# A change to a kernel

A Trainium2 kernel in Tile. Each change is traced through the code before it is run; then its result is given, and at the end why.

## The inputs

From the reference program:

~~~python
D_MODEL = 1024
BATCH = 1
SEQ = 512
DEPTH = 2
N_EVEN = (DEPTH + 1) // 2
N_ODD = DEPTH // 2
NORM_EPS = 1e-6
SSD_HEAD_DIM = 64
SSD_HEADS = 16
SSD_GROUPS = 2
SSD_HEADS_PER_GROUP = SSD_HEADS // SSD_GROUPS
SSD_STATE = 128
SSD_CHUNK = 128
CONV_WIDTH = 4
D_SSM = SSD_HEADS * SSD_HEAD_DIM
CONV_DIM = D_SSM + 2 * SSD_GROUPS * SSD_STATE
GLA_HEADS = 4
GLA_KEY_DIM = D_MODEL // 2
GLA_VAL_DIM = D_MODEL
GLA_HEAD_K = GLA_KEY_DIM // GLA_HEADS
GLA_HEAD_V = GLA_VAL_DIM // GLA_HEADS
GLA_GATE_RANK = 16
GLA_GATE_NORM = 16.0
GLA_CHUNK = 64
IN_SIZES = (D_SSM, CONV_DIM, SSD_HEADS, GLA_KEY_DIM, GLA_KEY_DIM, GLA_VAL_DIM, GLA_VAL_DIM, GLA_GATE_RANK)
IN_COLS = sum(IN_SIZES)
MIX_WIDTH = D_SSM + GLA_VAL_DIM
MLA_HEADS = 16
MLA_NOPE = 64
MLA_ROPE = 32
MLA_V = 64
MLA_Q_RANK = 384
MLA_KV_RANK = 256
ROPE_THETA = 10000.0
ATTN_BLOCK = 128
FFN_HIDDEN = -(-(8 * D_MODEL) // (3 * 256)) * 256
kernel_name = 'hybrid_ssd_gla_mla_trunk'
~~~

The reference program's inputs, by name, type and shape:

~~~text
x: float32 [1, 512, 1024]
mix_norm_even: float32 [1, 1024]
w_in_even: float32 [1, 1024, 5664]
conv_w: float32 [1, 4, 1536]
conv_b: float32 [1, 1536]
dt_bias: float32 [1, 16]
a_log: float32 [1, 16]
d_skip: float32 [1, 16]
ssd_norm: float32 [1, 1024]
gla_gk_w2: float32 [1, 16, 512]
gla_gk_b: float32 [1, 512]
gla_norm: float32 [1, 256]
w_out_even: float32 [1, 2048, 1024]
mix_norm_odd: float32 [1, 1024]
w_dqkv: float32 [1, 1024, 672]
q_lora_norm: float32 [1, 384]
w_uq: float32 [1, 384, 1536]
kv_lora_norm: float32 [1, 256]
w_ukv: float32 [1, 256, 2048]
q_nope_norm: float32 [1, 64]
q_rope_norm: float32 [1, 32]
k_nope_norm: float32 [1, 64]
k_rope_norm: float32 [1, 32]
w_o_mla: float32 [1, 1024, 1024]
ffn_norm: float32 [2, 1024]
w_gate: float32 [2, 1024, 2816]
w_up: float32 [2, 1024, 2816]
w_down: float32 [2, 2816, 1024]
~~~

## The kernel

This version passes the check below. Parts that the changes do not touch are left out, as marked.

~~~python
from contextlib import ExitStack
import concourse.bass as bass
import concourse.tile as tile
from concourse import mybir
from concourse.masks import make_identity
from concourse._compat import with_exitstack
F32 = mybir.dt.float32
F32R = mybir.dt.float32r
I32 = mybir.dt.int32
AF = mybir.ActivationFunctionType
ALU = mybir.AluOpType
AX = mybir.AxisListType
PSUM = bass.MemoryType.PSUM
DRAM = bass.MemoryType.DRAM
P = 128
T = 512
D = 1024
KD = 8
HID = 2816
KH = HID // P
EPS = 1e-6
AHEAD = 200
PV = {}
_n = 0
for _name, _cols in (
    ("n_even", 8), ("n_odd", 8), ("n_ffn", 16), ("ssd_norm", 8), ("gla_norm", 2),
    ("conv_w", 48), ("conv_b", 12), ("d_skip", 8), ("gk_b", 4), ("q_lora", 3),
    ("kv_lora", 2), ("q_gain", 1), ("k_gain", 1),
):
    PV[_name] = _n
    _n += _cols
NPV = _n
@with_exitstack
def kernel_body(ctx: ExitStack, tc: tile.TileContext, A, yT, stop=99):
    nc = tc.nc
    V, S, G, E = nc.vector, nc.scalar, nc.gpsimd, nc.tensor
    const = ctx.enter_context(tc.tile_pool(name="const", bufs=1))
    res = ctx.enter_context(tc.tile_pool(name="res", bufs=1))
    wp = ctx.enter_context(tc.tile_pool(name="wp", bufs=3))
    pacc = ctx.enter_context(tc.tile_pool(name="pacc", bufs=5, space=PSUM))
    paux = ctx.enter_context(tc.tile_pool(name="paux", bufs=3, space=PSUM))
    dpool = ctx.enter_context(tc.tile_pool(name="dpool", bufs=1, space=DRAM))
    cnt = [0]
    def nm(s):
        cnt[0] += 1
        return f"{s}_{cnt[0]}"
    def acc():
        return pacc.tile([P, T], F32, tag="acc", name=nm("acc"))
    def aux():
        return paux.tile([P, T], F32, tag="aux", name=nm("aux"))
    X = []
    for c in range(KD):
        t = res.tile([P, T], F32, tag=f"x{c}", name=f"x{c}")
        nc.sync.dma_start(t, A["xT"][c * P:(c + 1) * P, :])
        X.append(t)
    pv = const.tile([P, NPV], F32, name="pv")
    nc.scalar.dma_start(pv, A["pv"])
    def col(name, i=0, lo=0, hi=P):
        j = PV[name] + i
        return pv[lo:hi, j:j + 1]
    ident = const.tile([P, P], F32, name="ident")
    make_identity(nc, ident)
    ones = const.tile([P, 32], F32, name="ones")
    G.memset(ones, 1.0)
    sel = const.tile([P, 4, P], F32, name="sel")
# ... lines 66 to 68 left out
    tri = const.tile([P, P], F32, name="tri")
# ... lines 70 to 72 left out
    tri_i = const.tile([P, P], I32, name="tri_i")
# ... lines 74 to 76 left out
    def split(raw_ap, th, tl, bufs, pool):
        hi = pool.tile([P, T], F32R, tag=th, name=nm(th), bufs=bufs)
        lo = pool.tile([P, T], F32R, tag=tl, name=nm(tl), bufs=bufs)
        S.copy(hi, raw_ap)
        V.tensor_tensor(lo, raw_ap, hi.bitcast(F32), ALU.subtract)
        return hi, lo
    def weight(src, kc, m):
        with tc.high_priority(offset=AHEAD):
            return weight_now(src, kc, m)
    def weight_now(src, kc, m):
        raw = wp.tile([P, KD * P], F32, tag="wraw", name=nm("wraw"), bufs=2)
        r = raw[:, :kc * m]
        nc.sync.dma_start(r.rearrange("p (k m) -> p k m", k=kc), src)
        hi = wp.tile([P, KD * P], F32R, tag="whi", name=nm("whi"))
        lo = wp.tile([P, KD * P], F32R, tag="wlo", name=nm("wlo"))
        S.copy(hi[:, :kc * m], r)
        V.tensor_tensor(lo[:, :kc * m], r, hi.bitcast(F32)[:, :kc * m], ALU.subtract)
        return (hi[:, :kc * m].rearrange("p (k m) -> p k m", k=kc),
                lo[:, :kc * m].rearrange("p (k m) -> p k m", k=kc))
    def mm3(out, ah, al, bh, bl, first, last):
        E.matmul(out, ah, bh, start=first, stop=False)
        E.matmul(out, ah, bl, start=False, stop=False)
        E.matmul(out, al, bh, start=False, stop=last)
    def dense(ps, w, xs):
        n = len(xs)
        for k, (xh, xl) in enumerate(xs):
            mm3(ps, w[0][:, k, :], w[1][:, k, :], xh, xl, k == 0, k == n - 1)
    def rsqrt(pool, m, shape, tag):
        h = pool.tile(shape, I32, tag=tag + "i", name=nm(tag + "i"), bufs=1)
        y = pool.tile(shape, F32, tag=tag + "y", name=nm(tag + "y"), bufs=1)
        t = pool.tile(shape, F32, tag=tag + "t", name=nm(tag + "t"), bufs=1)
        V.tensor_scalar(h, m.bitcast(I32), 1, None, ALU.logical_shift_right)
        V.tensor_scalar(y.bitcast(I32), h, -1.0, float(0x5F3759DF), ALU.mult, ALU.add)
        for _ in range(3):
            V.tensor_tensor(t, y, y, ALU.mult)
            V.scalar_tensor_tensor(t, m, -0.5, t, ALU.mult, ALU.mult)
            V.scalar_tensor_tensor(y, t, 1.5, y, ALU.add, ALU.mult)
        return y
    def rstd(ssq, n, pool, tag):
        ps = aux()
        for c in range(4):
            E.matmul(ps[32 * c:32 * c + 32, :P], ones, ssq[:, c * P:(c + 1) * P],
                     start=True, stop=True)
        m = const.tile([P, P], F32, tag="rs_m", name=nm("rs_m"))
        V.tensor_scalar(m, ps[:, :P], 1.0 / n, EPS, ALU.mult, ALU.add)
        y = rsqrt(const, m, [P, P], "rs")
        pb = aux()
        for c in range(4):
            E.matmul(pb[:, c * P:(c + 1) * P], sel[:, c, :], y, start=True, stop=True)
        R = pool.tile([P, T], F32, tag=tag, name=nm(tag), bufs=1)
        S.copy(R, pb)
        return R
    class Norm:
        def __init__(self, gain, off, pool=res):
            self.gain, self.off, self.pool = gain, off, pool
            self.parts = []
            self.ssq = None
        def add(self, c):
            x = X[c]
            hi = self.pool.tile([P, T], F32R, tag=f"xh{c}", name=nm("xh"))
            lo = self.pool.tile([P, T], F32R, tag=f"xl{c}", name=nm("xl"))
            g = col(self.gain, self.off + c)
            S.activation(hi, x, AF.Copy, scale=g)
            V.scalar_tensor_tensor(lo, x, g, hi.bitcast(F32), ALU.mult, ALU.subtract)
            self.parts.append((hi, lo))
            sq = res.tile([P, T], F32, tag="sq", name=nm("sq"), bufs=2)
            S.activation(sq, x, AF.Square)
            if self.ssq is None:
                self.ssq = sq
            else:
                s2 = res.tile([P, T], F32, tag="ssq", name=nm("ssq"), bufs=2)
                V.tensor_tensor(s2, self.ssq, sq, ALU.add)
                self.ssq = s2
        def done(self):
            self.R = rstd(self.ssq, D, res, "R")
            return self.R
    def tok_scalar(R):
        ps = aux()
        for c in range(4):
            E.transpose(ps[:, c * P:(c + 1) * P], R[:, c * P:(c + 1) * P], ident)
        r = const.tile([P, 4], F32, tag="rtok", name=nm("rtok"))
        V.tensor_copy(r, ps.rearrange("p (c x) -> p c x", c=4)[:, :, 0])
        return r
    def gate(pool, tag, ps, R, bufs):
        h = pool.tile([P, T], F32, tag="cva", name=nm(tag + "h"), bufs=2)
        V.scalar_tensor_tensor(h, ps, 0.5, R, ALU.mult, ALU.mult)
        t = pool.tile([P, T], F32, tag="cvt", name=nm(tag + "t"), bufs=2)
        S.activation(t, h, AF.Tanh)
        g = pool.tile([P, T], F32, tag=tag, name=nm(tag), bufs=bufs)
        V.scalar_tensor_tensor(g, t, 1.0, h, ALU.add, ALU.mult)
        return g
# ... lines 168 to 170 left out
    R = nrm.done()
    xp = nrm.parts
    def out_round(r, parts, nxt=None):
        for m2 in range(4):
            w = weight(A["w_out"][r, m2], 4, 256)
            for j in range(2):
                m = 2 * m2 + j
                ps = acc()
                dense(ps, (w[0][:, :, j * P:(j + 1) * P], w[1][:, :, j * P:(j + 1) * P]), parts)
                V.tensor_tensor(X[m], X[m], ps, ALU.add)
                if nxt is not None:
                    nxt.add(m)
    ffn_norm = Norm("n_ffn", 0)
    mixp = tc.tile_pool(name="mixp", bufs=8)
    mix = mixp.__enter__()
    def to_parts(src):
        return split(src, "mxh", "mxl", 5, mix)
    with tc.tile_pool(name="gkp", bufs=1) as gkp:
        rtok = tok_scalar(R)
        w = weight(A["w_dtgk"], KD, 48)
        ps = acc()
        dense(ps[:48], w, xp)
        dg = gkp.tile([48, T], F32, name="dg")
        V.tensor_tensor(dg, ps[:48], R[:48], ALU.mult)
        w2 = gkp.tile([48, T], F32, name="w2")
        nc.scalar.dma_start(w2[32:48, :], A["gk_w2"])
        dtb = gkp.tile([P, 16], F32, name="dtb")
        nc.scalar.dma_start(dtb, A["dt_bias"].partition_broadcast(P))
        alog = gkp.tile([P, 16], F32, name="alog")
        nc.scalar.dma_start(alog, A["a_log"].partition_broadcast(P))
        rmask = gkp.tile([P, T], F32, name="rmask")
        G.memset(rmask, 1.0)
        G.memset(rmask.rearrange("p (c j) -> p c j", c=8)[:, :, 0:1], 0.0)
        gcum = gkp.tile([P, 4, T], F32, name="gcum")
        with tc.tile_pool(name="gkt", bufs=1) as gkt:
            ga = gkt.tile([P, 4, T], F32, name="ga")
            gm = gkt.tile([P, 4, T], F32, name="gm")
            for h in range(4):
                ps = aux()
                E.matmul(ps, w2[32:48, h * P:(h + 1) * P], dg[32:48, :], start=True, stop=True)
                S.activation(ga[:, h, :], ps, AF.Abs, bias=col("gk_b", h))
                V.tensor_scalar(gm[:, h, :], ps, col("gk_b", h), 0.0, ALU.add, ALU.min)
            ge = gkt.tile([P, 4, T], F32, name="ge")
            S.activation(ge, ga, AF.Exp, scale=-1.0)
            S.activation(ga, ge, AF.Ln, bias=1.0)
            V.tensor_tensor(gm, gm, ga, ALU.subtract)
            for h in range(4):
                V.tensor_tensor_scan(gcum[:, h, :], rmask, gm[:, h, :], 0.0, ALU.mult, ALU.add)
        ps = aux()
        for c in range(4):
            E.transpose(ps[:, 16 * c:16 * c + 16], dg[0:16, c * P:(c + 1) * P], ident[0:16, 0:16])
        dr = gkp.tile([P, 4, 16], F32, name="dr")
        V.tensor_tensor(dr, ps[:, :64].rearrange("p (c h) -> p c h", c=4),
                        dtb.unsqueeze(1).to_broadcast([P, 4, 16]), ALU.add)
        da = gkp.tile([P, 4, 16], F32, name="da")
        S.activation(da, dr, AF.Abs)
        S.activation(da, da, AF.Exp, scale=-1.0)
        db = gkp.tile([P, 4, 16], F32, name="db")
        V.tensor_scalar(db, da, 2.0, None, ALU.add)
        V.reciprocal(db, db)
        V.tensor_tensor(da, da, db, ALU.mult)
        V.tensor_tensor(db, da, da, ALU.mult)
        dp = gkp.tile([P, 4, 16], F32, name="dp")
        V.tensor_scalar(dp, db, 1.0 / 15, None, ALU.mult)
        for n in (13, 11, 9, 7, 5, 3):
            V.scalar_tensor_tensor(dp, dp, 1.0 / n, db, ALU.add, ALU.mult)
        V.scalar_tensor_tensor(dp, dp, 1.0, da, ALU.add, ALU.mult)
        V.tensor_scalar(dr, dr, 0.0, None, ALU.max)
        dt = gkp.tile([P, 4, 16], F32, name="dt")
        V.scalar_tensor_tensor(dt, dp, 2.0, dr, ALU.mult, ALU.add)
        av = gkp.tile([P, 16], F32, name="av")
        S.activation(av, alog, AF.Exp)
        at = gkp.tile([P, 4, 16], F32, name="at")
        V.scalar_tensor_tensor(at, dt, -1.0, av.unsqueeze(1).to_broadcast([P, 4, 16]),
                               ALU.mult, ALU.mult)
        ps = aux()
        for c in range(4):
            E.matmul(ps[:16, c * P:(c + 1) * P], at[:, c, :], tri, start=True, stop=True)
        acf = gkp.tile([16, T], F32, name="acf")
        V.tensor_copy(acf, ps[:16])
        acd = dpool.tile([16, T], F32, name="acd")
        nc.sync.dma_start(acd, acf)
        ps = aux()
        for c in range(4):
            E.transpose(ps[:, 16 * c:16 * c + 16], acf[:, c * P:(c + 1) * P], ident[0:16, 0:16])
        act = gkp.tile([P, 4, 16], F32, name="act")
        V.tensor_copy(act, ps[:, :64].rearrange("p (c h) -> p c h", c=4))
        with tc.tile_pool(name="ssd", bufs=2) as sp:
            cw = sp.tile([P, 60], F32, name="cw", bufs=1)
            j = PV["conv_w"]
            V.tensor_scalar(cw, pv[:, j:j + 60], 0.5, None, ALU.mult)
            def conv(i, tag, bufs):
                w = weight(A["w_xbc"][i], KD, P)
                ps = acc()
                dense(ps, w, xp)
                xpad = sp.tile([P, T + 3], F32, tag="xpad", name=nm("xpad"))
                G.memset(xpad[:, 0:3], 0.0)
                V.tensor_tensor(xpad[:, 3:], ps, R, ALU.mult)
                a = sp.tile([P, T], F32, tag="cva", name=nm("cva"))
                S.activation(a, xpad[:, 3:], AF.Identity, bias=cw[:, 48 + i:49 + i],
                             scale=cw[:, 36 + i:37 + i])
                for k in range(3):
                    V.scalar_tensor_tensor(a, xpad[:, k:k + T], cw[:, 12 * k + i:12 * k + i + 1], a,
                                           ALU.mult, ALU.add)
                t = sp.tile([P, T], F32, tag="cvt", name=nm("cvt"))
                S.activation(t, a, AF.Tanh)
                o = sp.tile([P, T], F32, tag=tag, name=nm(tag), bufs=bufs)
                V.scalar_tensor_tensor(o, t, 1.0, a, ALU.add, ALU.mult)
                return o
            def group(g):
                bT = conv(8 + g, "bT", 1)
                cT = conv(10 + g, "cT", 2)
                ps = aux()
                for c in range(4):
                    E.matmul(ps[:, c * P:(c + 1) * P], bT[:, c * P:(c + 1) * P],
                             cT[:, c * P:(c + 1) * P], start=True, stop=True)
                cb = sp.tile([P, 4, P], F32, tag="cb", name=nm("cb"))
                V.tensor_tensor(cb, ps.rearrange("p (c l) -> p c l", c=4),
                                tri.unsqueeze(1).to_broadcast([P, 4, P]), ALU.mult)
                ps = aux()
                for c in range(3):
                    E.transpose(ps[:, c * P:(c + 1) * P], bT[:, c * P:(c + 1) * P], ident)
                btok = sp.tile([P, 3, P], F32, tag="btok", name=nm("btok"))
                S.copy(btok, ps[:, :3 * P].rearrange("p (c l) -> p c l", c=3))
                return cb, cT, btok
            def z_gate(f):
                w = weight(A["w_z"][f], KD, P)
                ps = acc()
                dense(ps, w, xp)
                return gate(sp, "z", ps, R, 2)
            def core(f, xs, zg, cb, cT, btok):
                acb = sp.tile([P, 2, T], F32, tag="acb", name=nm("acb"))
                nc.sync.dma_start(acb, acd[2 * f:2 * f + 2, :].partition_broadcast(P))
                last = acb.rearrange("p h (c l) -> p c h l", c=4)[:, :, :, P - 1]
                te = sp.tile([P, 3, 2], F32, tag="te", name=nm("te"))
                V.tensor_tensor(te, last[:, 0:3, :], act[:, 0:3, 2 * f:2 * f + 2], ALU.subtract)
                S.activation(te, te, AF.Exp)
                cd = sp.tile([P, 2, 2], F32, tag="cd", name=nm("cd"))
                S.activation(cd, last[:, 1:3, :], AF.Exp)
                mt = sp.tile([P, 2, 4, P], F32, tag="mt", name=nm("mt"))
                for h in range(2):
                    for c in range(4):
                        V.tensor_scalar(mt[:, h, c, :], acb[:, h, c * P:(c + 1) * P],
                                        act[:, c, 2 * f + h:2 * f + h + 1], 0.0,
                                        ALU.subtract, ALU.min)
                S.activation(mt, mt, AF.Exp)
                for h in range(2):
                    V.tensor_tensor(mt[:, h], mt[:, h], cb, ALU.mult)
                ea = sp.tile([P, 3 * P], F32, tag="ea", name=nm("ea"))
                for h in range(2):
                    S.activation(ea[64 * h:64 * h + 64, :], acb[64 * h:64 * h + 64, h, P:], AF.Exp)
                ps = aux()
                for c in range(4):
                    E.transpose(ps[:, c * P:(c + 1) * P], xs[:, c * P:(c + 1) * P], ident)
                xdt = sp.tile([P, 4, 2, 64], F32, tag="xdt", name=nm("xdt"))
                V.tensor_tensor(xdt, ps.rearrange("p (c h e) -> p c h e", c=4, h=2),
                                dt[:, :, 2 * f:2 * f + 2].unsqueeze(3).to_broadcast([P, 4, 2, 64]),
                                ALU.mult)
                xde = sp.tile([P, 3, 2, 64], F32, tag="xde", name=nm("xde"), bufs=1)
                V.tensor_tensor(xde, xdt[:, 0:3], te.unsqueeze(3).to_broadcast([P, 3, 2, 64]),
                                ALU.mult)
                pst = aux()
                for c in range(3):
                    E.matmul(pst[:, c * P:(c + 1) * P], btok[:, c, :],
                             xde[:, c].rearrange("p h e -> p (h e)"), start=True, stop=True)
                hs = sp.tile([P, 3, P], F32, tag="hs", name=nm("hs"), bufs=1)
                S.copy(hs[:, 0, :], pst[:, 0:P])
                for c in (1, 2):
                    for h in range(2):
                        V.scalar_tensor_tensor(hs[:, c, 64 * h:64 * h + 64],
                                               hs[:, c - 1, 64 * h:64 * h + 64],
                                               cd[:, c - 1, h:h + 1],
                                               pst[:, c * P + 64 * h:c * P + 64 * h + 64],
                                               ALU.mult, ALU.add)
                pd = aux()
                for c in range(4):
                    for h in range(2):
                        E.matmul(pd[64 * h:64 * h + 64, c * P:(c + 1) * P], xdt[:, c, h, :],
                                 mt[:, h, c, :], start=True, stop=True)
                po = aux()
                for c in range(3):
                    E.matmul(po[:, c * P:(c + 1) * P], hs[:, c, :], cT[:, (c + 1) * P:(c + 2) * P],
                             start=True, stop=True)
                y = sp.tile([P, T], F32, tag="y", name=nm("y"), bufs=5)
                V.scalar_tensor_tensor(y, xs, col("d_skip", f), pd, ALU.mult, ALU.add)
                V.tensor_tensor(ea, po[:, :3 * P], ea, ALU.mult)
                V.tensor_tensor(y[:, P:], y[:, P:], ea, ALU.add)
                V.tensor_tensor(y, y, zg, ALU.mult)
                return y
            def group_norm(g, ys, ssq):
                Rg = rstd(ssq, 512, sp, "Rg")
                parts = []
                for j, y in enumerate(ys):
                    V.scalar_tensor_tensor(y, y, col("ssd_norm", 4 * g + j), Rg, ALU.mult, ALU.mult)
                    parts.append(to_parts(y))
                return parts
            rounds = []
            for f in range(8):
                g = f // 4
                if f % 4 == 0:
                    bc = group(g)
                    ys, ssq = [], None
                xs = conv(f, "xs", 3)
                zg = z_gate(f)
                if f == 4:
                    out_round(0, rounds[0])
                y = core(f, xs, zg, *bc)
                ys.append(y)
                sq = res.tile([P, T], F32, tag="sq", name=nm("ysq"), bufs=2)
                S.activation(sq, y, AF.Square)
                if ssq is not None:
                    V.tensor_tensor(sq, ssq, sq, ALU.add)
                ssq = sq
                if f % 4 == 3:
                    rounds.append(group_norm(g, ys, ssq))
        with tc.tile_pool(name="gla", bufs=2) as gp:
            scb = []
            for j in range(2):
                t = gp.tile([P, 4, P], F32, name=f"sc{j}", bufs=1)
                G.memset(t, 0.0)
                scb.append(t)
            def inner(h, after_dense=None):
                gc = gcum[:, h, :]
                gc8 = gc.rearrange("p (c j) -> p c j", c=8)
                el = gp.tile([P, 8], F32, tag="el", name=nm("el"))
                S.activation(el, gc8[:, :, 63], AF.Exp, scale=1.0 / 16)
                el2 = el.rearrange("p (r two) -> p r two", two=2)
                w = weight(A["w_q"][h], KD, P)
                ps = acc()
                dense(ps, w, xp)
                e1 = gp.tile([P, T], F32, tag="e1", name=nm("e1"))
                S.activation(e1, gc, AF.Exp, scale=1.0 / 16)
                qd = gp.tile([P, T], F32, tag="qd", name=nm("qd"))
                V.scalar_tensor_tensor(qd, ps, P ** -0.5, R, ALU.mult, ALU.mult)
                V.tensor_tensor(qd, qd, e1, ALU.mult)
                qp = gp.tile([P, 4, 2, 64], F32, tag="qp", name=nm("qp"))
                qd4 = qd.rearrange("p (r two j) -> p r two j", r=4, two=2)
                S.copy(qp[:, :, 0, :], qd4[:, :, 0, :])
                V.tensor_tensor(qp[:, :, 1, :], qd4[:, :, 1, :],
                                el2[:, :, 0:1].to_broadcast([P, 4, 64]), ALU.mult)
                w = weight(A["w_k"][h], KD, P)
                ps = acc()
                dense(ps, w, xp)
                kr = gp.tile([P, T], F32, tag="kr", name=nm("kr"))
                V.tensor_tensor(kr, ps, R, ALU.mult)
                e2 = gp.tile([P, T], F32, tag="e1", name=nm("e1"))
                S.activation(e2, gc, AF.Exp, scale=-1.0 / 16)
                ki = gp.tile([P, T], F32, tag="ki", name=nm("ki"))
                V.tensor_tensor(ki, kr, e2, ALU.mult)
                e3 = gp.tile([P, T], F32, tag="e1", name=nm("e3"))
                V.tensor_tensor(e3.rearrange("p (c j) -> p c j", c=8),
                                gc8[:, :, 63:64].to_broadcast([P, 8, 64]), gc8, ALU.subtract)
                S.activation(e3, e3, AF.Exp, scale=1.0 / 16)
                ke = kr
                V.tensor_tensor(ke, kr, e3, ALU.mult)
                kp = gp.tile([P, 4, 2, 64], F32, tag="kp", name=nm("kp"))
                ke4 = ke.rearrange("p (r two j) -> p r two j", r=4, two=2)
                V.tensor_tensor(kp[:, :, 0, :], ke4[:, :, 0, :],
                                el2[:, :, 1:2].to_broadcast([P, 4, 64]), ALU.mult)
                S.copy(kp[:, :, 1, :], ke4[:, :, 1, :])
                wv = [weight(A["w_v"][h, j], 4, 256) for j in range(2)]
                v = gp.tile([P, 4, 256], F32, tag="v", name=nm("v"))
                for i in range(4):
                    ps = acc()
                    for k in range(KD):
                        wh, wl = wv[k // 4]
                        xh, xl = xp[k]
                        mm3(ps[:, :256], xh[:, i * P:(i + 1) * P], xl[:, i * P:(i + 1) * P],
                            wh[:, k % 4, :], wl[:, k % 4, :], k == 0, k == KD - 1)
                    S.activation(v[:, i, :], ps[:, :256], AF.Copy, scale=rtok[:, i:i + 1])
                if after_dense is not None:
                    after_dense()
                ps = aux()
                for r in range(4):
                    a, b, d = r * P, r * P + 64, r * P + P
                    E.matmul(ps[0:64, a:b], ki[:, a:b], qd[:, a:b], start=True, stop=True)
                    E.matmul(ps[64:P, b:d], ki[:, b:d], qd[:, b:d], start=True, stop=True)
                    E.matmul(ps[0:64, b:d], ke[:, a:b], qd[:, b:d], start=True, stop=True)
                sc = scb[h % 2]
                ps4 = ps.rearrange("p (r q) -> p r q", r=4)
                V.copy_predicated(sc[0:64], tri_i[0:64].unsqueeze(1).to_broadcast([64, 4, P]), ps4[0:64])
                V.copy_predicated(sc[64:P, :, 64:P],
                                  tri_i[64:P, 64:P].unsqueeze(1).to_broadcast([64, 4, 64]),
                                  ps4[64:P, :, 64:P])
                ps = aux()
                for r in range(3):
                    E.transpose(ps[:, r * P:(r + 1) * P], kp[:, r].rearrange("p two j -> p (two j)"), ident)
                kt = gp.tile([P, 3, P], F32, tag="kt", name=nm("kt"))
                S.copy(kt, ps[:, :3 * P].rearrange("p (r d) -> p r d", r=3))
                ed = gp.tile([P, 4], F32, tag="ed", name=nm("ed"))
                V.tensor_tensor(ed, el2[:, :, 0], el2[:, :, 1], ALU.mult)
                st = gp.tile([P, 3, 256], F32, tag="st", name=nm("st"), bufs=1)
                for r in range(3):
                    ps = aux()
                    E.matmul(ps[:, :256], kt[:, r, :], v[:, r, :], start=True, stop=True)
                    if r == 0:
                        S.copy(st[:, 0, :], ps[:, :256])
                    else:
                        V.scalar_tensor_tensor(st[:, r, :], st[:, r - 1, :], ed[:, r:r + 1], ps[:, :256],
                                               ALU.mult, ALU.add)
                os, ssq = [], None
                for e in range(2):
                    ps = aux()
                    for r in range(4):
                        o = ps[:, r * P:(r + 1) * P]
                        E.matmul(o, v[:, r, e * P:(e + 1) * P], sc[:, r, :], start=True, stop=(r == 0))
                        if r:
                            E.matmul(o, st[:, r - 1, e * P:(e + 1) * P],
                                     qp[:, r].rearrange("p two j -> p (two j)"), start=False, stop=True)
                    o = gp.tile([P, T], F32, tag="o", name=nm("o"), bufs=5)
                    S.copy(o, ps)
                    os.append(o)
                    sq = res.tile([P, T], F32, tag="sq", name=nm("osq"), bufs=2)
                    S.activation(sq, o, AF.Square)
                    if e:
                        V.tensor_tensor(sq, sq, ssq, ALU.add)
                    ssq = sq
                Ro = rstd(ssq, 256, gp, "Ro")
                for e in range(2):
                    V.scalar_tensor_tensor(os[e], os[e], col("gla_norm", e), Ro, ALU.mult, ALU.mult)
                return os
            def outer(h, os):
                parts = []
                for e in range(2):
                    w = weight(A["w_g"][2 * h + e], KD, P)
                    ps = acc()
                    dense(ps, w, xp)
                    gg = gate(gp, "g", ps, R, 1)
                    V.tensor_tensor(os[e], os[e], gg, ALU.mult)
                    parts.append(to_parts(os[e]))
                return parts
# ... lines 502 to 510 left out
            out_round(3, p23, ffn_norm)
    mixp.__exit__(None, None, None)
    def ffn(layer, norm, nxt, held):
        R = norm.done()
        xp = norm.parts
        with tc.tile_pool(name="ffn", bufs=2) as fp:
            hid = []
            for c in range(KH):
                w = weight(A["w_gate"][layer, c], KD, P)
                pg = acc()
                dense(pg, w, xp)
                w = weight(A["w_up"][layer, c], KD, P)
                pu = acc()
                dense(pu, w, xp)
                g = fp.tile([P, T], F32, tag="fg", name=nm("fg"))
                V.tensor_tensor(g, pg, R, ALU.mult)
                S.activation(g, g, AF.Silu)
                u = fp.tile([P, T], F32, tag="fu", name=nm("fu"))
                V.tensor_tensor(u, pu, R, ALU.mult)
                V.tensor_tensor(u, u, g, ALU.mult)
                if c < held:
                    hid.append(split(u, f"xh{c}", f"xl{c}", 1, res))
                else:
                    hid.append(split(u, "fhh", "fhl", KH - held, fp))
            for m in range(KD):
                ps = acc()
                k0 = 0
                for j, n in enumerate((8, 8, 6)):
                    w = weight(A["w_down"][layer, m][:, k0:k0 + n, :], n, P)
                    for k in range(n):
                        mm3(ps, w[0][:, k, :], w[1][:, k, :], *hid[k0 + k], k0 + k == 0, k0 + k == KH - 1)
                    k0 += n
                V.tensor_tensor(X[m], X[m], ps, ALU.add)
                if nxt is not None:
                    nxt.add(m)
                else:
                    nc.sync.dma_start(yT[m * P:(m + 1) * P, :], X[m])
    mla_norm = Norm("n_odd", 0)
    ffn(0, ffn_norm, mla_norm if stop > 1 else None, 0)
    if stop <= 1:
        return
    R = mla_norm.done()
    xp = mla_norm.parts
    with tc.tile_pool(name="mla", bufs=2) as mp, tc.tile_pool(name="mla1", bufs=1) as m1:
        r1 = tok_scalar(R)
        tabs = []
        for who in ("q", "k"):
            gr = m1.tile([P, 32], F32, name="gr" + who)
            nc.scalar.dma_start(gr, A[who + "_rope_norm"].partition_broadcast(P))
            cs = m1.tile([P, 2, 4, 32], F32, name="cs" + who)
# ... lines 561 to 567 left out
        am = m1.tile([P, T], F32, name="am")
        G.memset(am, 0.0)
        G.affine_select(out=am[:, 3 * P:], in_=am[:, 3 * P:], compare_op=ALU.is_ge, fill=-1e30, base=0,
                        pattern=[[-1, P]], channel_multiplier=1)
        w = weight(A["w_kr"], KD, 32)
        ps = acc()
        dense(ps[:32], w, xp)
        krr = m1.tile([32, T], F32, name="krr")
        V.tensor_copy(krr, ps[:32])
        lora, lsq = {}, {}
        for who, n0, n in (("q", 0, 3), ("kv", 3, 2)):
            lora[who], ssq = [], None
            for c in range(n):
                w = weight(A["w_dqkv"][n0 + c], KD, P)
                ps = acc()
                dense(ps, w, xp)
                hi = m1.tile([P, T], F32R, name=nm("lh"))
                lo = m1.tile([P, T], F32R, name=nm("ll"))
                g = col(who + "_lora", c)
                S.activation(hi, ps, AF.Copy, scale=g)
                V.scalar_tensor_tensor(lo, ps, g, hi.bitcast(F32), ALU.mult, ALU.subtract)
                lora[who].append((hi, lo))
                sq = mp.tile([P, T], F32, tag="lsq", name=nm("lsq"))
                S.activation(sq, ps, AF.Square)
                if ssq is not None:
                    V.tensor_tensor(sq, sq, ssq, ALU.add)
                ssq = sq
            lsq[who] = ssq
        ps = aux()
        for j, who in enumerate(("q", "kv")):
            for i in range(4):
                E.matmul(ps[:, 4 * j + i:4 * j + i + 1], lsq[who][:, i * P:(i + 1) * P], ones[:, 0:1],
                         start=True, stop=True)
        lm = m1.tile([P, 2, 4], F32, name="lm")
        V.tensor_scalar(lm[:, 0], ps[:, 0:4], 1.0 / 384, None, ALU.mult)
        V.tensor_scalar(lm[:, 1], ps[:, 4:8], 1.0 / 256, None, ALU.mult)
        r1b = r1.unsqueeze(1).to_broadcast([P, 2, 4])
        V.tensor_tensor(lm, lm, r1b, ALU.mult)
        V.tensor_tensor(lm, lm, r1b, ALU.mult)
        V.tensor_scalar(lm, lm, EPS, None, ALU.add)
        cf = rsqrt(m1, lm, [P, 2, 4], "lr")
        V.tensor_tensor(cf, cf, r1b, ALU.mult)
        def rope(dst, src, tab, shape):
            h = shape[2]
            ra = tab[:, 0].unsqueeze(2).to_broadcast(shape)
            rb = tab[:, 1].unsqueeze(2).to_broadcast(shape)
            t = mp.tile(shape, F32, tag=f"rt{h}", name=nm("rt"), bufs=1)
            V.tensor_tensor(t[:, :, :, 0:16], src[:, :, :, 16:32], rb[:, :, :, 0:16], ALU.mult)
            V.tensor_tensor(t[:, :, :, 16:32], src[:, :, :, 0:16], rb[:, :, :, 16:32], ALU.mult)
            V.tensor_tensor(dst, src, ra, ALU.mult)
            V.tensor_tensor(dst, dst, t, ALU.add)
        ps = aux()
        for i in range(4):
            E.transpose(ps[:, 32 * i:32 * i + 32], krr[:, i * P:(i + 1) * P], ident[0:32, 0:32])
        kt = m1.tile([P, 4, 1, 32], F32, name="krtok")
        V.tensor_tensor(kt[:, :, 0, :], ps[:, :P].rearrange("p (i r) -> p i r", i=4),
                        r1.unsqueeze(2).to_broadcast([P, 4, 32]), ALU.mult)
        ksq = m1.tile([P, 4, 32], F32, name="krsq")
        V.tensor_tensor(ksq, kt[:, :, 0, :], kt[:, :, 0, :], ALU.mult)
        km = m1.tile([P, 4], F32, name="krm")
# ... lines 628 to 631 left out
        kro = m1.tile([P, 4, 1, 32], F32, name="kro")
        rope(kro, kt, tabs[1], [P, 4, 1, 32])
        ps = aux()
        for i in range(4):
            E.transpose(ps[0:32, i * P:(i + 1) * P], kro[:, i, 0, :], ident)
        NK = 6
        kT = []
        for j in range(NK):
            t = m1.tile([96, T], F32, name=f"kT{j}")
# ... lines 641 to 644 left out
            kT.append(t)
        scale = 96 ** -0.5
        oparts = []
        def project(g):
            qs = mp.tile([P, 4, 4, 96], F32, tag="qs", name=nm("qs"))
            wqs = [weight(A["w_uq"][g, j], 3, 192) for j in range(2)]
            for i in range(4):
                ps = acc()
                for j in range(2):
                    for k in range(3):
                        lh, ll = lora["q"][k]
                        mm3(ps[:, j * 192:(j + 1) * 192], lh[:, i * P:(i + 1) * P], ll[:, i * P:(i + 1) * P],
                            wqs[j][0][:, k, :], wqs[j][1][:, k, :], k == 0, k == 2)
                S.activation(qs[:, i].rearrange("p h d -> p (h d)"), ps[:, :384], AF.Copy,
                             scale=cf[:, 0, i:i + 1])
            wkv = weight(A["w_ukv"][g], 2, 512)
            ks = mp.tile([P, 4, 4, 64], F32, tag="ks", name=nm("ks"))
            v = mp.tile([P, 4, 4, 64], F32, tag="v", name=nm("v"))
            for i in range(4):
                ps = acc()
                for k in range(2):
                    lh, ll = lora["kv"][k]
# ... lines 667 to 671 left out
            sq = mp.tile([P, 16, 96], F32, tag="sq", name=nm("sq"), bufs=1)
            st = mp.tile([P, 3, 16], F32, tag="st", name=nm("st"))
# ... lines 674 to 684 left out
            rr = mp.tile([P, 16, 32], F32, tag="rr", name=nm("rr"), bufs=1)
# ... lines 686 to 691 left out
        def attend(g, qs, ks, v):
            for hp in range(2):
# ... lines 694 to 706 left out
                for j in range(2):
# ... lines 708 to 711 left out
                    qT = mp.tile([96, T], F32, tag="qT", name=nm("qT"), bufs=4)
                    S.activation(qT, ps[0:96, :], AF.Copy, scale=col("q_gain", 0, 0, 96))
                    sc = mp.tile([P, 10 * P], F32, tag="sc", name=nm("sc"))
                    mx = mp.tile([P, 4], F32, tag="mx", name=nm("mx"))
                    rs = mp.tile([P, 4], F32, tag="rs", name=nm("rs"))
# ... lines 717 to 735 left out
                    pt = mp.tile([P, 10 * P], F32, tag="pt", name=nm("pt"))
# ... lines 737 to 767 left out
    with tc.tile_pool(name="xw2", bufs=1) as xw2:
# ... lines 769 to 780 left out
    def pieces(w, kc, m):
        return np.ascontiguousarray(w.reshape(kc, P, -1, m).transpose(2, 1, 0, 3))
# ... lines 783 to 803 left out
    def cols(vec):
        return vec.reshape(-1, P).T
# ... lines 806 to 826 left out
def kernel(**inputs):
# ... lines 828 to 834 left out
    for name, a in laid.items():
        arrays[f"in_{name}_dram"] = a
        args[name] = nc.dram_tensor(f"in_{name}_dram", a.shape, mybir.dt.from_np(a.dtype), kind="ExternalInput").ap()
    out = nc.dram_tensor("out_0_dram", (D, T), F32, kind="ExternalOutput").ap()
# ... lines 839 to 844 left out
~~~

## The check

Each version is built for the chip and then run in the instruction-level simulator with its race detector on. The run must end, and the outputs must be finite and agree with the reference within bounds. A version can fail by a data race, a semaphore race, a deadlock, NaN or inf, wrong values, a read of memory that it has not written, or a refusal by the build. The simulator fills memory that was never written with NaN and refuses most reads of bytes that still belong to an earlier tile. Tile gives a tile its slot at its first write; tiles of one tag take their slots in the order in which the code first writes them, while other ready work may be reordered; a deadlock over slots is found when the kernel is built.

## Change 1, to the kernel above

~~~diff
--- before.py
+++ after.py
@@ -20,6 +20,7 @@
 KH = HID // P
 EPS = 1e-6
 AHEAD = 200
+VALUES = (1, 2, 3, 4)
 PV = {}
 _n = 0
 for _name, _cols in (
@@ -144,9 +145,8 @@
             if self.ssq is None:
                 self.ssq = sq
             else:
-                s2 = res.tile([P, T], F32, tag="ssq", name=nm("ssq"), bufs=2)
-                V.tensor_tensor(s2, self.ssq, sq, ALU.add)
-                self.ssq = s2
+                V.tensor_tensor(sq, self.ssq, sq, ALU.add)
+                self.ssq = sq
         def done(self):
             self.R = rstd(self.ssq, D, res, "R")
             return self.R
@@ -186,51 +186,51 @@
     def to_parts(src):
         return split(src, "mxh", "mxl", 5, mix)
     with tc.tile_pool(name="gkp", bufs=1) as gkp:
+        gkt_pool = tc.tile_pool(name="gkt", bufs=1)
+        gkt = gkt_pool.__enter__()
         rtok = tok_scalar(R)
         w = weight(A["w_dtgk"], KD, 48)
         ps = acc()
         dense(ps[:48], w, xp)
-        dg = gkp.tile([48, T], F32, name="dg")
+        dg = gkt.tile([48, T], F32, name="dg")
         V.tensor_tensor(dg, ps[:48], R[:48], ALU.mult)
-        w2 = gkp.tile([48, T], F32, name="w2")
+        w2 = gkt.tile([48, T], F32, name="w2")
         nc.scalar.dma_start(w2[32:48, :], A["gk_w2"])
-        dtb = gkp.tile([P, 16], F32, name="dtb")
+        dtb = gkt.tile([P, 16], F32, name="dtb")
         nc.scalar.dma_start(dtb, A["dt_bias"].partition_broadcast(P))
-        alog = gkp.tile([P, 16], F32, name="alog")
+        alog = gkt.tile([P, 16], F32, name="alog")
         nc.scalar.dma_start(alog, A["a_log"].partition_broadcast(P))
-        rmask = gkp.tile([P, T], F32, name="rmask")
+        rmask = gkt.tile([P, T], F32, name="rmask")
         G.memset(rmask, 1.0)
         G.memset(rmask.rearrange("p (c j) -> p c j", c=8)[:, :, 0:1], 0.0)
         gcum = gkp.tile([P, 4, T], F32, name="gcum")
-        with tc.tile_pool(name="gkt", bufs=1) as gkt:
-            ga = gkt.tile([P, 4, T], F32, name="ga")
-            gm = gkt.tile([P, 4, T], F32, name="gm")
-            for h in range(4):
-                ps = aux()
-                E.matmul(ps, w2[32:48, h * P:(h + 1) * P], dg[32:48, :], start=True, stop=True)
-                S.activation(ga[:, h, :], ps, AF.Abs, bias=col("gk_b", h))
-                V.tensor_scalar(gm[:, h, :], ps, col("gk_b", h), 0.0, ALU.add, ALU.min)
-            ge = gkt.tile([P, 4, T], F32, name="ge")
-            S.activation(ge, ga, AF.Exp, scale=-1.0)
-            S.activation(ga, ge, AF.Ln, bias=1.0)
-            V.tensor_tensor(gm, gm, ga, ALU.subtract)
-            for h in range(4):
-                V.tensor_tensor_scan(gcum[:, h, :], rmask, gm[:, h, :], 0.0, ALU.mult, ALU.add)
+        ga = gkt.tile([P, 4, T], F32, name="ga")
+        gm = gkt.tile([P, 4, T], F32, name="gm")
+        for h in range(4):
+            ps = aux()
+            E.matmul(ps, w2[32:48, h * P:(h + 1) * P], dg[32:48, :], start=True, stop=True)
+            S.activation(ga[:, h, :], ps, AF.Abs, bias=col("gk_b", h))
+            V.tensor_scalar(gm[:, h, :], ps, col("gk_b", h), 0.0, ALU.add, ALU.min)
+        S.activation(ga, ga, AF.Exp, scale=-1.0)
+        S.activation(ga, ga, AF.Ln, bias=1.0)
+        V.tensor_tensor(gm, gm, ga, ALU.subtract)
+        for h in range(4):
+            V.tensor_tensor_scan(gcum[:, h, :], rmask, gm[:, h, :], 0.0, ALU.mult, ALU.add)
         ps = aux()
         for c in range(4):
             E.transpose(ps[:, 16 * c:16 * c + 16], dg[0:16, c * P:(c + 1) * P], ident[0:16, 0:16])
-        dr = gkp.tile([P, 4, 16], F32, name="dr")
+        dr = gkt.tile([P, 4, 16], F32, name="dr")
         V.tensor_tensor(dr, ps[:, :64].rearrange("p (c h) -> p c h", c=4),
                         dtb.unsqueeze(1).to_broadcast([P, 4, 16]), ALU.add)
-        da = gkp.tile([P, 4, 16], F32, name="da")
+        da = gkt.tile([P, 4, 16], F32, name="da")
         S.activation(da, dr, AF.Abs)
         S.activation(da, da, AF.Exp, scale=-1.0)
-        db = gkp.tile([P, 4, 16], F32, name="db")
+        db = gkt.tile([P, 4, 16], F32, name="db")
         V.tensor_scalar(db, da, 2.0, None, ALU.add)
         V.reciprocal(db, db)
         V.tensor_tensor(da, da, db, ALU.mult)
         V.tensor_tensor(db, da, da, ALU.mult)
-        dp = gkp.tile([P, 4, 16], F32, name="dp")
+        dp = gkt.tile([P, 4, 16], F32, name="dp")
         V.tensor_scalar(dp, db, 1.0 / 15, None, ALU.mult)
         for n in (13, 11, 9, 7, 5, 3):
             V.scalar_tensor_tensor(dp, dp, 1.0 / n, db, ALU.add, ALU.mult)
@@ -238,15 +238,15 @@
         V.tensor_scalar(dr, dr, 0.0, None, ALU.max)
         dt = gkp.tile([P, 4, 16], F32, name="dt")
         V.scalar_tensor_tensor(dt, dp, 2.0, dr, ALU.mult, ALU.add)
-        av = gkp.tile([P, 16], F32, name="av")
+        av = gkt.tile([P, 16], F32, name="av")
         S.activation(av, alog, AF.Exp)
-        at = gkp.tile([P, 4, 16], F32, name="at")
+        at = gkt.tile([P, 4, 16], F32, name="at")
         V.scalar_tensor_tensor(at, dt, -1.0, av.unsqueeze(1).to_broadcast([P, 4, 16]),
                                ALU.mult, ALU.mult)
         ps = aux()
         for c in range(4):
             E.matmul(ps[:16, c * P:(c + 1) * P], at[:, c, :], tri, start=True, stop=True)
-        acf = gkp.tile([16, T], F32, name="acf")
+        acf = gkt.tile([16, T], F32, name="acf")
         V.tensor_copy(acf, ps[:16])
         acd = dpool.tile([16, T], F32, name="acd")
         nc.sync.dma_start(acd, acf)
@@ -254,7 +254,8 @@
         for c in range(4):
             E.transpose(ps[:, 16 * c:16 * c + 16], acf[:, c * P:(c + 1) * P], ident[0:16, 0:16])
         act = gkp.tile([P, 4, 16], F32, name="act")
-        V.tensor_copy(act, ps[:, :64].rearrange("p (c h) -> p c h", c=4))
+        V.tensor_scalar(act, ps[:, :64].rearrange("p (c h) -> p c h", c=4), -1.0, None, ALU.mult)
+        gkt_pool.__exit__(None, None, None)
         with tc.tile_pool(name="ssd", bufs=2) as sp:
             cw = sp.tile([P, 60], F32, name="cw", bufs=1)
             j = PV["conv_w"]
@@ -303,19 +304,17 @@
                 nc.sync.dma_start(acb, acd[2 * f:2 * f + 2, :].partition_broadcast(P))
                 last = acb.rearrange("p h (c l) -> p c h l", c=4)[:, :, :, P - 1]
                 te = sp.tile([P, 3, 2], F32, tag="te", name=nm("te"))
-                V.tensor_tensor(te, last[:, 0:3, :], act[:, 0:3, 2 * f:2 * f + 2], ALU.subtract)
+                V.tensor_tensor(te, last[:, 0:3, :], act[:, 0:3, 2 * f:2 * f + 2], ALU.add)
                 S.activation(te, te, AF.Exp)
                 cd = sp.tile([P, 2, 2], F32, tag="cd", name=nm("cd"))
                 S.activation(cd, last[:, 1:3, :], AF.Exp)
                 mt = sp.tile([P, 2, 4, P], F32, tag="mt", name=nm("mt"))
                 for h in range(2):
                     for c in range(4):
-                        V.tensor_scalar(mt[:, h, c, :], acb[:, h, c * P:(c + 1) * P],
-                                        act[:, c, 2 * f + h:2 * f + h + 1], 0.0,
-                                        ALU.subtract, ALU.min)
-                S.activation(mt, mt, AF.Exp)
+                        S.activation(mt[:, h, c, :], acb[:, h, c * P:(c + 1) * P], AF.Exp,
+                                     bias=act[:, c, 2 * f + h:2 * f + h + 1])
                 for h in range(2):
-                    V.tensor_tensor(mt[:, h], mt[:, h], cb, ALU.mult)
+                    V.scalar_tensor_tensor(mt[:, h], mt[:, h], 1.0, cb, ALU.min, ALU.mult)
                 ea = sp.tile([P, 3 * P], F32, tag="ea", name=nm("ea"))
                 for h in range(2):
                     S.activation(ea[64 * h:64 * h + 64, :], acb[64 * h:64 * h + 64, h, P:], AF.Exp)
@@ -364,6 +363,19 @@
                     V.scalar_tensor_tensor(y, y, col("ssd_norm", 4 * g + j), Rg, ALU.mult, ALU.mult)
                     parts.append(to_parts(y))
                 return parts
+            vt = {}
+            def values(h):
+                wv = [weight(A["w_v"][h, j], 4, 256) for j in range(2)]
+                v = gkp.tile([P, 4, 256], F32, name=f"v{h}")
+                for i in range(4):
+                    ps = acc()
+                    for k in range(KD):
+                        wh, wl = wv[k // 4]
+                        xh, xl = xp[k]
+                        mm3(ps[:, :256], xh[:, i * P:(i + 1) * P], xl[:, i * P:(i + 1) * P],
+                            wh[:, k % 4, :], wl[:, k % 4, :], k == 0, k == KD - 1)
+                    S.activation(v[:, i, :], ps[:, :256], AF.Copy, scale=rtok[:, i:i + 1])
+                vt[h] = v
             rounds = []
             for f in range(8):
                 g = f // 4
@@ -372,8 +384,10 @@
                     ys, ssq = [], None
                 xs = conv(f, "xs", 3)
                 zg = z_gate(f)
-                if f == 4:
+                if f == 5:
                     out_round(0, rounds[0])
+                if f in VALUES:
+                    values(VALUES.index(f))
                 y = core(f, xs, zg, *bc)
                 ys.append(y)
                 sq = res.tile([P, T], F32, tag="sq", name=nm("ysq"), bufs=2)
@@ -390,6 +404,7 @@
                 G.memset(t, 0.0)
                 scb.append(t)
             def inner(h, after_dense=None):
+                v = vt[h]
                 gc = gcum[:, h, :]
                 gc8 = gc.rearrange("p (c j) -> p c j", c=8)
                 el = gp.tile([P, 8], F32, tag="el", name=nm("el"))
@@ -428,16 +443,6 @@
                 V.tensor_tensor(kp[:, :, 0, :], ke4[:, :, 0, :],
                                 el2[:, :, 1:2].to_broadcast([P, 4, 64]), ALU.mult)
                 S.copy(kp[:, :, 1, :], ke4[:, :, 1, :])
-                wv = [weight(A["w_v"][h, j], 4, 256) for j in range(2)]
-                v = gp.tile([P, 4, 256], F32, tag="v", name=nm("v"))
-                for i in range(4):
-                    ps = acc()
-                    for k in range(KD):
-                        wh, wl = wv[k // 4]
-                        xh, xl = xp[k]
-                        mm3(ps[:, :256], xh[:, i * P:(i + 1) * P], xl[:, i * P:(i + 1) * P],
-                            wh[:, k % 4, :], wl[:, k % 4, :], k == 0, k == KD - 1)
-                    S.activation(v[:, i, :], ps[:, :256], AF.Copy, scale=rtok[:, i:i + 1])
                 if after_dense is not None:
                     after_dense()
                 ps = aux()
~~~

### Trace

1. Hunks in order.
   - `VALUES = (1, 2, 3, 4)` is a new constant.
   - `Norm.add` accumulates into `sq` (pool `res`, 2 slots). The tag `ssq` (2 slots) disappears.
   - Pool `gkt` opens earlier through `__enter__`. It now holds `dg`, `w2`, `dtb`, `alog`, `rmask`, `dr`, `da`, `db`, `dp`, `av`, `at` and `acf`. `ge` is replaced by in-place work on `ga`.
   - `act` holds the negated cumulative sum, and `gkt` closes after it.
   - `te` adds instead of subtracting. `mt` becomes eight Exp activations with `bias=act`, then `min 1.0` fused with the multiply by `cb`.
   - `values(h)` writes `v0`..`v3` ([P, 4, 256] F32) in pool `gkp`. `out_round(0, ...)` moves from f=4 to f=5.
   - `inner` takes `v = vt[h]`, and its own `w_v` block goes.

2. `Norm.add`: does the running sum deadlock over two slots? Trip c=0 holds sq0. Trip c=1 writes sq1, then `V.tensor_tensor(sq, self.ssq, sq, ALU.add)` reads sq0, which frees it. Trip c=2 takes sq0's slot while sq1 holds the sum. Trip c=7 is the same, and `rstd` reads the last one. At most two are alive. The add writes over its own second input at equal addresses in 1x fp32, element for element. `out_round` passes `nxt` only with `ffn_norm` among the printed calls, after the printed gated work, so the SSD sums do not interleave with it there. The order in lines 502 to 510 is left out.

3. Life of the `gkt` tiles: is any of them read after `gkt_pool.__exit__`? `dg`'s last reader is the transpose into `ps`; `acf`'s are the DMA to `acd` and the second transpose; `rmask`'s is the scan; `at`'s is the matmul with `tri`. All stand before the exit. The later readers use `gcum`, `dt`, `act` (in `gkp`), `acd` (DRAM) and `rtok` (`const`). The nesting is last in, first out. `S.activation(ga, ga, AF.Exp, scale=-1.0)` then Ln is in place over data fully written by the four Abs trips, so nothing unwritten is read.

4. The sign of `act`: every printed reader must be turned. Old `te` was last - act; new `te` is last + (-act). Old `mt` was exp(min(acb - act, 0)); the new form computes exp(acb - act) and then min with 1.0. Since exp is monotone, the two agree. `cd` and `ea` read `acb`, which comes from `acd`, and that was written from the unnegated `acf`. The values match.

5. Does the unclamped Exp overflow? For l earlier than s, acb[l] - act[s] is positive, as large as the decay summed over 128 tokens. Above about 88, exp gives +inf. The next line, `V.scalar_tensor_tensor(mt[:, h], mt[:, h], 1.0, cb, ALU.min, ALU.mult)`, makes it 1.0 before multiplying by the masked `cb`, so no inf times 0 reaches `y`. An inf could still exist in `mt`. Its occurrence depends on `a_log` and `dt_bias`, whose values are not printed. This remains a possible fault, not a certain one.

6. Operand legality of the eight activations: the bias is a [P, 1] SBUF column `act[:, c, 2f+h:2f+h+1]`, and the Trainium skill's ScalarE page allows a per-partition pointer bias applied before the function. f=7, h=1 gives column 15 of 16. The scalar-tensor-tensor has two SBUF inputs, both starting at partition 0. `act`'s `tensor_scalar` reads PSUM once. All are legal.

7. `values`: f=1 gives h=0, f=4 gives h=3, so all four `vt` keys exist before `inner`. `A["w_v"]` loads fit `wraw` (4 x 256 = 1024 columns). Two weight pairs are live against three `whi`/`wlo` slots; the next request after `z_gate` finds its predecessors consumed. At i=0..3 each `acc` holds 256 columns in one bank, `start` at k=0 and `stop` at k=7, drained by the activation; five slots suffice. `rtok` and `xp` were written earlier.

8. Do `v0`..`v3` share one slot, being one variable in a `bufs=1` pool? The printed `kT` tiles are named `kT{j}` from one variable `t` in a one-buffer pool, and all are kept in a list together, so distinct names, with no `tag=`, give distinct slots. The four `v` tiles therefore occupy 4 x 4096 = 16384 bytes, and `gkp` stays open through both inner pools.

9. `out_round(0)` at f=5: four `mxh`/`mxl` pairs from f=3 wait in five slots. Group 1 asks for new ones only at f=7, after f=5 has read the old ones. `y` uses five slots: those of group 0 were read by `to_parts` at f=3. No cycle.

10. SBUF during `ssd`, bytes per partition, rounded to 32:
    - `res`: X 16384, xh and xl 32768, `sq` 4096, `R` 2048 = 55296 (59392 before, with `ssq`).
    - `const`: `pv` 512, `ident` 512, `ones` 128, `sel` 2048, `tri` 512, `tri_i` 512, `rs_m` 512, the three `rs` tiles 1536, `rtok` 32 = 6304.
    - `wp`: 8192 + 12288 + 12288 = 32768. `mix`: 10 x 2048 = 20480.
    - `gkp` now: `gcum` 8192, `dt` 256, `act` 256, `v` 16384 = 25088. Before: 2048 x 4 (`dg`, `w2`, `rmask`, `acf`) + 8192 + 64 x 3 + 256 x 7 = 18368.

11. `ssd`, unchanged: cw 256, xpad 4160, cva 4096, cvt 4096, bT 2048, cT 4096, xs 6144, cb 4096, btok 3072, z 4096, acb 8192, te 64, cd 64, mt 8192, ea 3072, xdt 4096, xde 1536, hs 1536, y 10240, Rg 2048 = 75200.

12. Totals. Before: 59392 + 6304 + 32768 + 20480 + 18368 + 75200 = 212512. After: 55296 + 6304 + 32768 + 20480 + 25088 + 75200 = 215136. The Trainium skill's SBUF page gives 224 KiB less 16 KiB of descriptor scratch, about 208 KiB, which is 212992. The old version fits with 480 bytes to spare; the new one is 2144 bytes over. The freed 4096 + 9664 = 13760 bytes do not cover the 16384 of `v`.

13. Could the excess vanish in time? `v0` is written at f=1 and read only in `inner`, after `ssd` closes, so all four are alive by f=4. The `ssd` tags used later (`xs`, `y`, `Rg` at f=7) belong to a pool still open. `xh`/`xl` serve `values`, `conv` and `inner`, and `wp` serves everything. None of it can be given back meanwhile. The page's "about" on the limit leaves some doubt.

14. In the `gla` phase 8192 bytes of `v` leave that pool against a net 2624 gained outside, so that phase shrinks.

15. Weighing: the space excess is met at build, ahead of the possible inf in `mt`. Logic, signs and slot order hold. The forecast is a refusal for lack of space, with overflow in the unclamped Exp second.

Verdict before the run: the build refuses it (chance of passing: 33 in 100).

### Result

The version was refused by the build.

~~~text
ValueError: Not enough space for pool "ssd" with 73.4375 kb per partition, max_allocated=0 in MemoryType.SB. There was 71.1875 kb per partition left
  Pool allocated at kernel.py:259
  line 845, in kernel: kernel_body(tc, args, out)
~~~

## Trying a fix

Step 12 found this excess. "ssd" asks 73.4375 kb, step 11's 75200 bytes; 71.1875 kb, or 72896, remain, so 2304 bytes must go. `cb` and `btok` are made once per group and last read in that group's final core, so their second buffers, 2048 and 1536 bytes, are spare.

~~~diff
--- before.py
+++ after.py
@@ -286,5 +286,5 @@
                     E.matmul(ps[:, c * P:(c + 1) * P], bT[:, c * P:(c + 1) * P],
                              cT[:, c * P:(c + 1) * P], start=True, stop=True)
-                cb = sp.tile([P, 4, P], F32, tag="cb", name=nm("cb"))
+                cb = sp.tile([P, 4, P], F32, tag="cb", name=nm("cb"), bufs=1)
                 V.tensor_tensor(cb, ps.rearrange("p (c l) -> p c l", c=4),
                                 tri.unsqueeze(1).to_broadcast([P, 4, P]), ALU.mult)
@@ -292,5 +292,5 @@
                 for c in range(3):
                     E.transpose(ps[:, c * P:(c + 1) * P], bT[:, c * P:(c + 1) * P], ident)
-                btok = sp.tile([P, 3, P], F32, tag="btok", name=nm("btok"))
+                btok = sp.tile([P, 3, P], F32, tag="btok", name=nm("btok"), bufs=1)
                 S.copy(btok, ps[:, :3 * P].rearrange("p (c l) -> p c l", c=3))
                 return cb, cT, btok
~~~

The pool "ssd" falls from 75200 to 71616 bytes against 72896, leaving 1280. Group 1 writes `cb` and `btok` at f=4, waiting only for readers in the core of f=3, which need nothing of group 1, so no cycle arises. The `gla` pool loses 8192 bytes of `v` against 2624 more outside. What remains is a possible inf in `mt`, which the `min` with 1.0 turns finite, and the left-out lines. Chance of passing: 86 in 100.

The patched version produced NaN or inf.

~~~text
NonfiniteError: dt.float32@acb_320_1962_set+512:[[1024, 128], [1, 128]]_acted has 735 nonfinite elements, 4.486083984375%
~~~

### A second try, on top of the first

The space fault is gone: the kernel builds and runs, and the fault that step 5 left open now shows. The message names `acb` at offset 512 with row step 1024, which is h=1, c=0 of the [P, 2, T] tile, and 735 of its 128 x 128 results are nonfinite. The change moved the subtraction into `bias=act[...]` of the Exp and placed `ALU.min` after it. For columns earlier than the partition's token, acb - act is positive; past about 88 Exp gives inf, and the check refuses it before the `min` with 1.0 can act. A repair must bound the argument before Exp. `act` is negated, so an add followed by a minimum with 0.0 does it; `te`, `cd` and `ea` have arguments of at most zero.

~~~diff
--- before.py
+++ after.py
@@ -312,6 +312,8 @@
                 for h in range(2):
                     for c in range(4):
-                        S.activation(mt[:, h, c, :], acb[:, h, c * P:(c + 1) * P], AF.Exp,
-                                     bias=act[:, c, 2 * f + h:2 * f + h + 1])
+                        V.tensor_scalar(mt[:, h, c, :], acb[:, h, c * P:(c + 1) * P],
+                                        act[:, c, 2 * f + h:2 * f + h + 1], 0.0,
+                                        ALU.add, ALU.min)
+                S.activation(mt, mt, AF.Exp)
                 for h in range(2):
                     V.scalar_tensor_tensor(mt[:, h], mt[:, h], 1.0, cb, ALU.min, ALU.mult)
~~~

Every argument of this Exp is now at most zero, so no inf arises, and adding the negated `act` equals the former subtraction. The later `min` with 1.0 leaves such values as they are. All eight slices of `mt` are written before the one Exp, and no tile is added, so the space stays at 71616 bytes. The remaining risk is a fault in later phases, such as `values` feeding `inner`, which the run had perhaps not reached. Chance of passing: 92 in 100.

The patched version passed the check.

The run confirms both cures: the pool fits, and the argument of Exp is bounded before Exp; the patched version was not run on a chip. It gives up the second buffers of `cb` and `btok`, and the part of the change that folded the subtraction into the Exp's bias. The `ALU.min` with 1.0 after it is now redundant and could go. By the code it already turned the inf into 1.0 before the multiply by `cb`, so the second patch removes a nonfinite intermediate that the check refuses, not a wrong output. The two `bufs=1` were not tested apart.

## Why change 1 failed

The deciding rule comes from the first message: a pool must fit in the bytes per partition still free when it is placed; the size of about 208 KiB is from a skill page. Before the change, `v` lived in the later pool `gla`, so the two never had to fit together.

The second rule comes from the second message: the check refuses a nonfinite result of an activation, even where a later instruction would bound it. Before the change, `ALU.min` with 0.0 stood ahead of the Exp.

On a chip. The build refuses this version, so no program exists and nothing reaches a chip.

The trace in hindsight. The forecast was right, by the right cause. Steps 10 to 12 decided it. Step 12 is false in "the new one is 2144 bytes over": the message gives 2304. The 160 bytes between them do not follow from the printed lines. They make that step's "480 bytes to spare" false as well: 72896 + 2624 - 75200 leaves the old version 320. The message gives the bytes left and not the limit, so the 160 may lie in the limit or in the tiles; the excess itself is settled. Step 5's possible fault proved real once the space was mended: inf arose in `mt`, and that the next line bounds it did not satisfy the check. Step 2 leaned lightly on an order partly in left-out lines.

To carry over. When tiles move into a pool that stays open around a nearly full inner pool, add up all pools open at the same time in bytes per partition, and set the bytes freed against the bytes added. When a clamp moves from before an Exp to after it, ask whether the Exp alone can overflow.
